# A change to a kernel

A Trainium2 kernel in raw Bass. Each change is traced through the code before it is run; then its result is given, and at the end why.

## The inputs

From the reference program:

~~~python
D_MODEL = 2048
BATCH = 1
SEQ = 256
DEPTH = 1
MEM_LEN = 256
ATTN_HEADS = 8
HEAD_DIM = 128
ATTN_WIDTH = ATTN_HEADS * HEAD_DIM
CONV_WIDTH = D_MODEL // 2
MIX_WIDTH = ATTN_WIDTH + CONV_WIDTH
IN_WIDTH = 3 * ATTN_WIDTH + 3 * CONV_WIDTH
CONV_K = 3
MOBA_BLOCK = 256
MOBA_TOPK = 3
Q_CHUNK = 16
XATTN_HEADS = 4
XATTN_HEAD_DIM = 128
XATTN_WIDTH = XATTN_HEADS * XATTN_HEAD_DIM
D_FF = ((int(8 * D_MODEL / 3) + 255) // 256) * 256
RMS_EPS = 1e-6
NEG = -1e30
kernel_name = "hymba_moba_shortconv_macaron"
_drawn_inputs = setup_inputs
def setup_inputs(seed: int = 0) -> dict:
    key = jax.random.key(seed)
    ks = jax.random.split(key, 24)
    L, D, F = DEPTH, D_MODEL, D_FF
    nrm = lambda k, shape, fan_in: jax.random.normal(k, shape, jnp.float32) * (fan_in ** -0.5)
    gain = lambda k, shape: 1.0 + 0.02 * jax.random.normal(k, shape, jnp.float32)
    return {
        "x": jax.random.normal(ks[0], (BATCH, SEQ, D), jnp.float32),
        "mem": jax.random.normal(ks[1], (BATCH, MEM_LEN, D), jnp.float32),
        "ffn1_norm": gain(ks[2], (L, D)),
        "ffn1_w_gate": nrm(ks[3], (L, D, F), D),
        "ffn1_w_up": nrm(ks[4], (L, D, F), D),
        "ffn1_w_down": nrm(ks[5], (L, F, D), F),
        "mix_norm": gain(ks[6], (L, D)),
        "w_in": nrm(ks[7], (L, D, IN_WIDTH), D),
        "conv_w": nrm(ks[8], (L, CONV_K, CONV_WIDTH), CONV_K),
        "attn_out_norm": gain(ks[9], (L, ATTN_WIDTH)),
        "conv_out_norm": gain(ks[10], (L, CONV_WIDTH)),
        "w_out": nrm(ks[11], (L, MIX_WIDTH, D), MIX_WIDTH),
        "xattn_norm": gain(ks[12], (L, D)),
        "mem_norm": gain(ks[13], (L, D)),
        "xattn_w_q": nrm(ks[14], (L, D, XATTN_WIDTH), D),
        "xattn_w_kv": nrm(ks[15], (L, D, 2 * XATTN_WIDTH), D),
        "xattn_w_o": nrm(ks[16], (L, XATTN_WIDTH, D), XATTN_WIDTH),
        "ffn2_norm": gain(ks[17], (L, D)),
        "ffn2_w_gate": nrm(ks[18], (L, D, F), D),
        "ffn2_w_up": nrm(ks[19], (L, D, F), D),
        "ffn2_w_down": nrm(ks[20], (L, F, D), F),
        "final_norm": gain(ks[21], (D,)),
    }
def setup_inputs(seed=0):
    import zlib
    import numpy as np
    out = dict(_drawn_inputs(seed))
    spreads = {}
    factors = {'ffn1_norm': 4.814,
     'attn_out_norm': 5.751,
     'conv_out_norm': 5.818,
     'xattn_norm': 8.0,
     'mem_norm': 8.0,
     'ffn2_norm': 8.0,
     'final_norm': 2.763}
    for name, (base, spread) in spreads.items():
        noise = np.random.default_rng([zlib.crc32(name.encode()), seed]).standard_normal(out[name].shape)
        drawn = base * np.exp(spread * noise) if base else spread * noise
        out[name] = __import__('jax').numpy.asarray(drawn.astype(out[name].dtype))
    for name, factor in factors.items():
        out[name] = (out[name] * factor).astype(out[name].dtype)
    return out
~~~

## The kernel

This version passes the check below. Parts that the changes do not touch are left out, as marked.

~~~python
def build_program(nc, x, mem, gains, final_gain, ffn1_gate, ffn1_up, ffn1_down, w_in, w_out,
                  xattn_q, xattn_kv, xattn_o, ffn2_gate, ffn2_up, ffn2_down, out):
    import concourse.bass as bass
    from concourse import mybir
    from contextlib import ExitStack
    f32, f32r = mybir.dt.float32, mybir.dt.float32r
    ALU, ACT, AX = mybir.AluOpType, mybir.ActivationFunctionType, mybir.AxisListType
    P = 128
    S, D = x.shape
    F = ffn1_gate.shape[1]
    NB = 512
    TT = S // P
    KC = NB // P
    DK = D // P
    DB = D // NB
    FB = F // NB
    AH = w_in.shape[1] // 6 // P
    XH = xattn_q.shape[1] // P
    AW = AH * P
    CT = AW // P
    SCALE = float(P) ** -0.5
    EPS = 1e-6
    NEG = -1e30
    G_FFN1, G_MIX, G_MEM, G_X, G_FFN2 = (DK * j for j in range(5))
    G_ATT = 5 * DK
    G_CONV = G_ATT + AH
    G_TAPS = G_CONV + CT
    N_FFN1, N_MIX, N_MEM, N_X, N_FFN2, N_FINAL, N_ATT, N_CONV = range(8)
    LEAD, RING = 2, 3
    PERIOD = 3 * DB
    STEPS = FB - 1
    C_FFN1 = 0
# ... lines 33 to 35 left out
    C_MIX = C_MEMV + DB
    MIX_UNITS = w_in.shape[1] // NB
    C_OUTC = C_MIX + MIX_UNITS * DB
    C_OUTA = C_OUTC + 2 * DB
    C_XQ = C_OUTA + 2 * DB
    C_XO = C_XQ + DB
    C_FFN2 = C_XO + DB
    C_DOWN2 = C_FFN2 + 2 * DB + PERIOD * STEPS
    CHUNKS = C_DOWN2 + DB
    C_HEADS = C_OUTC - DB
    Q_X = 0
    Q_MEM = Q_X + 2 * DB
    Q_T1 = Q_MEM + 2 * DB
    Q_MIX = Q_T1 + 2 * FB
    Q_XN = Q_MIX + 2 * DB
    Q_N2 = Q_XN + 2 * DB
    Q_T2 = Q_N2 + 2 * DB
# ... lines 53 to 55 left out
    with ctx:
        at = [(nc.sbuf_base + 31) // 32 * 32]
        def place(name, shape, dt=f32, offset=None):
            size = 2 if dt == mybir.dt.bfloat16 else 4
            for n in shape[1:]:
                size *= n
            if offset is None:
                offset = at[0]
                at[0] += (size + 31) // 32 * 32
            return nc.alloc_sbuf_tensor_at(name, shape, dt, offset=offset)
        w_raw = place("w_raw", [P, RING, KC, NB])
        w_hi = place("w_hi", [P, RING, KC, NB], f32r)
        w_lo = place("w_lo", [P, RING, KC, NB], f32r)
        h = place("h", [P, TT, D])
        nt_hi = place("nt_hi", [P, DK, S], f32r)
        nt_lo = place("nt_lo", [P, DK, S], f32r)
# ... lines 72 to 76 left out
        ones = place("ones", [P, P])
        mask = place("mask", [P, 3, P])
        gain = place("gain", [P, G_TAPS + 3 * CT])
        squares = place("squares", [P, 8, TT, DB])
        var = place("var", [P, 8, TT])
        root = place("root", [P, 8, TT])
        rinv0 = place("rinv0", [P, 8, TT])
        newt = place("newt", [P, 8, TT])
        newt2 = place("newt2", [P, 8, TT])
        rstd = place("rstd", [P, 8, TT])
        xscale = place("xscale", [P, TT])
        HN = AH + XH
# ... lines 89 to 92 left out
        base = at[0]
        KB = 1024
# ... lines 95 to 100 left out
        cu = place("cu", [P, CT, S], offset=base)
        v = place("v", [P, TT, AW], offset=base)
        co = place("co", [P, CT, S], offset=base + 8 * KB)
        sq_a = place("sq_a", [P, AH, S], offset=base + 8 * KB)
        qT = place("qT", [P, AH, S], offset=base + 16 * KB)
        qxT = place("qxT", [P, XH, S], offset=base + 16 * KB)
        kT = place("kT", [P, AH, S], offset=base + 24 * KB)
        pr = place("pr", [P, 2, TT, S], offset=base + 32 * KB)
        pT = place("pT", [P, 2, TT * S], offset=base + 36 * KB)
# ... lines 110 to 115 stand in the diff
        tbank = [ctx.enter_context(nc.psum_tensor(f"tbank{b}", [P, NB], f32)) for b in range(2)]
        hbank = [pair[2][:, 0:NB], pair[2][:, NB:2 * NB], tbank[0][:, :], tbank[1][:, :]]
        def sem(name):
            return ctx.enter_context(nc.semaphore(name))
        x_in = [sem(f"x_in{d}") for d in range(DB)]
        mem_in = sem("mem_in")
        gain_in = sem("gain_in")
        gbc_in = sem("gbc_in")
        consts = sem("consts")
        raw_in = [sem(f"raw_in{s}") for s in range(RING)]
        hi_ready = sem("hi_ready")
        lo_ready = sem("lo_ready")
        chunk_done = sem("chunk_done")
        t_put = sem("t_put")
        t_hi = sem("t_hi")
        t_lo = sem("t_lo")
        gate_ready = sem("gate_ready")
        hidden_ready = sem("hidden_ready")
        h_ready = sem("h_ready")
        sq_ready = sem("sq_ready")
        var_ready = sem("var_ready")
        root_ready = sem("root_ready")
        rstd_ready = sem("rstd_ready")
# ... lines 139 to 144 stand in the diff
        tap_ready = sem("tap_ready")
        co_ready = sem("co_ready")
        co_hi = sem("co_hi")
        co_lo = sem("co_lo")
        qk_ready = sem("qk_ready")
# ... lines 150 to 156 stand in the diff
        p_ready = sem("p_ready")
        pT_put = sem("pT_put")
        pT_ready = sem("pT_ready")
        o_put = sem("o_put")
        o_hi = sem("o_hi")
# ... lines 162 to 164 left out
        GATE_PAIR, UP_PAIR = 0, 1
        DOWN_PAIRS = [2, 0, 1, 2]
        MEMK_PAIR, DOWN1_PAIRS, MEMV_PAIR = 0, [2, 1, 0, 2], 1
        XQ_PAIR = 0
        DOWN2_PAIRS = [0, 1, 2, 0]
# ... lines 170 to 174 left out
        def _(sp):
            def load(c, i, w, row, col):
                if c >= RING:
                    sp.wait_ge(lo_ready, chunks_to((c, i), 1 - RING))
                src = w[row, col].rearrange("(k p) n -> p k n", p=P)
                sp.dma_start(w_raw[:, c % RING], src).then_inc(raw_in[c % RING], 16)
            def rows(c):
                return slice(c * NB, (c + 1) * NB)
            def ffn_loads(c0, gate, up, down):
                for k in range(DB):
# ... lines 185 to 192 stand in the diff
                                     ).then_inc(mem_in, 16)
                for k in range(DB):
                    load(c0 + DB + k, 0, up, rows(k), rows(0))
# ... lines 196 to 224 left out
            sp.wait_ge(o_lo, HN)
            sp.dma_start(gbc[:, :], final_gain.partition_broadcast(P)).then_inc(gbc_in, 16)
# ... lines 227 to 229 left out
            for t in range(TT):
                for e in range(2):
                    n += 1
                    sp.wait_ge(y_ready, n)
                    cols = slice(e * D // 2, (e + 1) * D // 2)
                    sp.dma_start(out[t * P:(t + 1) * P, cols], h[:, t, cols]).then_inc(y_out, 16)
            sp.wait_ge(y_out, 16 * n)
        @block.gpsimd
        def _(pool):
            nc.gpsimd.memset(ones[:, :], 1.0).then_inc(consts, 1)
            nc.gpsimd.memset(mask[:, :, :], 0.0).then_inc(consts, 1)
            pool.wait_ge(consts, 2)
            nc.gpsimd.affine_select(out=ident[:, :], in_=ones[:, :], compare_op=ALU.is_equal, fill=0.0,
                                    base=0, pattern=[[-1, P]], channel_multiplier=1).then_inc(consts, 1)
            for b in (0, 2):
                nc.gpsimd.affine_select(out=mask[:, b, :], in_=mask[:, b, :], compare_op=ALU.is_ge, fill=NEG,
                                        base=0, pattern=[[-1, P]], channel_multiplier=1).then_inc(consts, 1)
        CONSTS = 5
        @block.tensor
# ... lines 249 to 290 stand in the diff
                    pe.wait_ge(t_lo, q - 1 + 2 * i)
                for j in range(2):
                    for t in range(TT):
# ... lines 294 to 297 left out
            def prep(q0, d, src=None):
                for b in range(2):
                    transpose_bank(q0 + 2 * d + b, 0, h if src is None else src, d * KC + 2 * b)
# ... lines 301 to 303 left out
            def prep_h(q0, d, adds):
                pe.wait_ge(h_ready, adds)
                prep(q0, d)
            def spread_rstd(n):
                pe.wait_ge(diag_ready, n)
                for t in range(TT):
                    last = nc.tensor.matmul(tbank[0][:, t * P:(t + 1) * P], ones[:, :], diag[:, t],
# ... lines 311 to 320 stand in the diff
                if hd >= 4:
                    pe.wait_ge(o_lo, hd - 3)
                if hd < AH:
# ... lines 324 to 329 stand in the diff
                last.then_inc(s_put, 1)
            CAUSAL = [(0, 0, 0), (1, 0, P), (1, 1, 2 * P)]
            FULL = [(0, 0, 0), (1, 0, P), (0, 1, 2 * P), (1, 1, 3 * P)]
            def transpose_probs(hd):
                pe.wait_ge(p_ready, hd + 1)
                for t, k, to in (CAUSAL if hd < AH else FULL):
                    last = nc.tensor.transpose(hbank[hd % 4][:, to:to + P],
                                               pr[:, hd % 2, t, k * P:(k + 1) * P], ident[:, :])
                last.then_inc(pT_put, 1)
            def head_out(hd):
                pe.wait_ge(pT_ready, hd + 1)
                b, t = hbank[hd % 4], pT[:, hd % 2]
                if hd < AH:
                    cols = slice(hd * P, (hd + 1) * P)
                    nc.tensor.matmul(b[:, 0:P], v[:, 0, cols], t[:, 0:P], start=True, stop=True)
                    nc.tensor.matmul(b[:, P:S], v[:, 0, cols], t[:, P:S], start=True, stop=False)
                    last = nc.tensor.matmul(b[:, P:S], v[:, 1, cols], t[:, S:S + P], start=False, stop=True)
                else:
                    cols = slice((hd - AH) * P, (hd - AH + 1) * P)
                    nc.tensor.matmul(b[:, 0:S], vx[:, 0, cols], t[:, 0:S], start=True, stop=False)
                    last = nc.tensor.matmul(b[:, 0:S], vx[:, 1, cols], t[:, S:2 * S], start=False, stop=True)
                last.then_inc(o_put, 1)
            def ffn_unit(c0, i, p, waits=None):
                for k in range(DB):
                    if waits:
                        waits(k)
                    tokens_chunk(c0 + k, i, p, NT, k * KC, k == 0, k == DB - 1)
                    yield k
            def ffn_down(c0, i, q, pairs):
                pe.wait_ge(t_lo, q + 2 + 2 * i)
                for d in range(DB):
                    tokens_chunk(c0 + d, i, pairs[d], AT, 0, True, True)
                    yield d
            def drained(steps):
                for _ in steps:
                    pass
            def ffn_loop(c0, q0):
                with pe.Fori(0, STEPS) as i:
                    drained(ffn_unit(c0, i, GATE_PAIR))
                    pe.wait_ge(hidden_ready, hidden_base[0] + 1 + i)
                    transpose_hidden(q0, i)
                    drained(ffn_unit(c0 + DB, i, UP_PAIR))
                    drained(ffn_down(c0 + 2 * DB, i, q0, DOWN_PAIRS))
                pe.wait_ge(hidden_ready, hidden_base[0] + FB)
                transpose_hidden(q0 + 2 * STEPS)
# ... lines 375 to 387 stand in the diff
                prep(Q_MEM, k, m)
            ffn_loop(C_FFN1 + 2 * DB, Q_T1)
            for k in columns_unit(C_MEMK, MEMK_PAIR, MT):
                if k == 1:
                    pe.wait_ge(t_lo, Q_MIX)
# ... lines 393 to 398 left out
            for k in range(DB):
# ... lines 400 to 402 left out
                if k == 1:
                    pe.wait_ge(t_lo, Q_MIX + 2 * DB)
                    spread_rstd(2)
            pe.wait_ge(t_lo, Q_MIX + 2 * DB)
# ... lines 407 to 420 left out
            for u, (_, kind, j) in enumerate(mix_units):
                c0, p = C_MIX + u * DB, u % 2
                if kind == "v":
                    for k in range(DB):
                        tokens_chunk(c0 + k, 0, p, NT, k * KC, k == 0, k == DB - 1)
                        if c0 + k >= C_HEADS:
                            head_insert(c0 + k - C_HEADS)
# ... lines 428 to 435 stand in the diff
                for e in range(2):
                    c = C_OUTC + 2 * d + e
                    tokens_chunk(c, 0, p, MT, AH + e * KC, e == 0, e == 1)
# ... lines 439 to 465 stand in the diff
                if d > 0:
                    prep_h(Q_N2, d - 1, DB * (FB + 2) + d)
            for k in ffn_unit(C_FFN2, 0, GATE_PAIR, lambda k: pe.wait_ge(t_lo, Q_N2 + 2 * k + 2)):
                if k == 0:
# ... lines 470 to 485 stand in the diff
            def bank_out(q, i, dst, k0, g=None):
                act.wait_ge(t_put, q + 1 + 2 * i)
                src = tbank[q % 2]
# ... lines 489 to 495 left out
            def prep_out(q0, d, dst, g):
                for b in range(2):
                    bank_out(q0 + 2 * d + b, 0, dst, d * KC + 2 * b, g)
# ... lines 499 to 516 stand in the diff
                    act.wait_ge(hidden_ready, b)
                for t in range(TT):
                    last = nc.scalar.activation(silu_g[:, t], pair[GATE_PAIR][:, t * NB:(t + 1) * NB], ACT.Silu,
# ... lines 520 to 529 left out
            def head_exp(hd):
                act.wait_ge(s_bias, hd + 1)
                b = hbank[hd % 4]
                if hd < AH:
                    parts = [(0, b[:, 0:P], P), (1, b[:, P:P + S], S)]
                else:
                    parts = [(t, b[:, t * S:(t + 1) * S], S) for t in range(TT)]
                if hd >= 2:
                    act.wait_ge(pT_put, hd - 1)
                for t, s, n in parts:
                    last = nc.scalar.activation(pr[:, hd % 2, t, 0:n], s, ACT.Exp, bias=sbias[:, hd, t:t + 1],
                                                scale=SCALE if hd < AH else xscale[:, t:t + 1],
                                                accum_out=ssum[:, hd, t:t + 1])
                last.then_inc(p_exp, 1)
            def head_probs_out(hd):
                act.wait_ge(pT_put, hd + 1)
                if hd >= 2:
                    act.wait_ge(o_put, hd - 1)
                n = S + P if hd < AH else 2 * S
                nc.scalar.copy(pT[:, hd % 2, 0:n], hbank[hd % 4][:, 0:n]).then_inc(pT_ready, 1)
            def head_out(hd):
                act.wait_ge(o_put, hd + 1)
                if hd < AH:
                    nc.scalar.activation(sq_a[:, hd, :], hbank[hd % 4][:, 0:S], ACT.Square)
                    nc.scalar.activation(mt_hi[:, hd, :], hbank[hd % 4][:, 0:S], ACT.Identity,
                                         scale=gain[:, G_ATT + hd:G_ATT + hd + 1]).then_inc(o_hi, 1)
                else:
                    nc.scalar.copy(mt_hi[:, hd - AH, :], hbank[hd % 4][:, 0:S]).then_inc(o_hi, 1)
            def head_post(slot):
                if 2 <= slot < AH + 2:
                    head_out(slot - 2)
                if 1 <= slot < AH + 1:
                    head_probs_out(slot - 1)
# ... lines 563 to 576 stand in the diff
                if k == 2:
                    square_root(N_FFN1)
                if k == DB - 1:
# ... lines 580 to 592 left out
            for d in range(DB):
# ... lines 594 to 596 left out
                act.wait_ge(h_ready, DB * (FB - 1) + d + 1)
# ... lines 598 to 609 left out
            for u, (_, kind, j) in enumerate(mix_units):
                c0, p = C_MIX + u * DB, u % 2
                for k in range(DB):
# ... lines 613 to 623 left out
                    if k == DB - 1 and kind == "b":
# ... lines 625 to 629 left out
                        nc.scalar.activation(cu[:, j * KC:(j + 1) * KC, :], co[:, j * KC:(j + 1) * KC, :],
                                             ACT.Square).then_inc(co_hi, 1)
# ... lines 632 to 650 left out
            for d in range(DB):
# ... lines 652 to 655 left out
                act.wait_ge(h_ready, DB * (FB + 1) + d + 1)
                square_sums(N_X, d, h)
            for k in range(DB):
                split(C_XQ + k + LEAD)
# ... lines 660 to 676 stand in the diff
                    prep_out(Q_N2, d - 1, nt_hi, G_FFN2)
                act.wait_ge(h_ready, DB * (FB + 2) + d + 1)
                square_sums(N_FFN2, d, h)
# ... lines 680 to 688 left out
            for k in range(DB):
                split(C_FFN2 + DB + k + LEAD)
            ffn_loop(C_FFN2 + 2 * DB, Q_T2, FB)
# ... lines 692 to 700 stand in the diff
            norms = [0]
            def own(ins, signal=None, value=None):
                if signal is None:
                    steps[0] += 1
                    signal, value = dve_step, steps[0]
                ins.then_inc(signal, 1)
                dve.wait_ge(signal, value)
# ... lines 708 to 713 stand in the diff
            def chunk_over(c, i=0):
                dve.wait_ge(chunk_done, chunks_to((c, i), 1))
            def bank_out(q, i, hi, lo, k0, g=None):
                dve.wait_ge(t_hi, q + 1 + 2 * i)
                src = tbank[q % 2]
# ... lines 719 to 726 left out
                last.then_inc(t_lo, 1)
            def prep_out(q0, d, hi, lo, g):
                for b in range(2):
                    bank_out(q0 + 2 * d + b, 0, hi, lo, d * KC + 2 * b, g)
# ... lines 731 to 754 stand in the diff
                    for t in range(TT):
                        last = nc.vector.tensor_scalar(diag[:, t], ident[:, :], rstd[:, norm, t:t + 1], None,
                                                       ALU.mult)
                    last.then_inc(diag_ready, 1)
            def add_to_h(c, i, d, p, scale):
                chunk_over(c, i)
                cols = slice(d * NB, (d + 1) * NB)
                if isinstance(scale, float):
                    nc.vector.scalar_tensor_tensor(
                        h[:, :, cols], pair[p][:, :].rearrange("p (t n) -> p t n", t=TT), scale, h[:, :, cols],
                        ALU.mult, ALU.add).then_inc(h_ready, 1)
                else:
# ... lines 767 to 770 left out
                    last.then_inc(h_ready, 1)
# ... lines 772 to 780 left out
            def ffn_loop(c0, q0, b0):
                with dve.Fori(0, STEPS) as i:
                    for k in range(PERIOD):
                        split(c0 + k + LEAD, i)
                        if k == DB - 1:
                            hidden_out(q0, i)
                        if k == 2 * DB - 1:
                            hidden_block(c0 + k, i, b0 + 1 + i)
# ... lines 789 to 794 stand in the diff
                return which[:, :].unsqueeze(1).to_broadcast([P, KC, S])
            def head_bias(hd):
                dve.wait_ge(s_put, hd + 1)
                b = hbank[hd % 4]
                if hd < AH:
# ... lines 800 to 803 left out
                    nc.vector.tensor_scalar(sbias[:, hd], smax[:, hd], -SCALE, None, ALU.mult).then_inc(s_bias, 1)
                else:
                    own(nc.vector.reduce_max(smax[:, hd], b[:, 0:2 * S].rearrange("p (t s) -> p t s", t=TT), AX.X))
                    nc.vector.scalar_tensor_tensor(sbias[:, hd], smax[:, hd], -1.0, xscale[:, :],
                                                   ALU.mult, ALU.mult).then_inc(s_bias, 1)
            def head_probs(hd):
                dve.wait_ge(p_exp, hd + 1)
                own(nc.vector.reciprocal(sinv[:, hd], ssum[:, hd]))
                for t in range(TT):
                    n = P if (hd < AH and t == 0) else S
                    last = nc.vector.tensor_scalar(pr[:, hd % 2, t, 0:n], pr[:, hd % 2, t, 0:n],
                                                   sinv[:, hd, t:t + 1], None, ALU.mult)
                last.then_inc(p_ready, 1)
            def head_out(hd):
                dve.wait_ge(o_hi, hd + 1)
                if hd < AH:
                    nc.vector.scalar_tensor_tensor(mt_lo[:, hd, :], hbank[hd % 4][:, 0:S],
                                                   gain[:, G_ATT + hd:G_ATT + hd + 1], mt_hi[:, hd, :],
                                                   ALU.mult, ALU.subtract).then_inc(o_lo, 1)
                else:
                    nc.vector.tensor_tensor(mt_lo[:, hd - AH, :], hbank[hd % 4][:, 0:S], mt_hi[:, hd - AH, :],
                                            ALU.subtract).then_inc(o_lo, 1)
            def head_post(slot):
                if slot < AH:
                    head_bias(slot)
                if 2 <= slot < AH + 2:
                    head_out(slot - 2)
# ... lines 831 to 844 stand in the diff
                split(C_FFN1 + DB + k + LEAD)
                prep_out(Q_MEM, k, mt_hi, mt_lo, G_MEM)
            hidden_block(C_FFN1 + 2 * DB - 1, 0, 0)
# ... lines 848 to 857 left out
            nc.vector.tensor_tensor(kxT[:, :, :], columns_of(MEMK_PAIR), over_rms(rb),
                                    ALU.mult).then_inc(memk_ready, 1)
# ... lines 860 to 872 left out
                    own(nc.vector.tensor_tensor(rb2[:, :], rb[:, :], rb[:, :], ALU.mult))
            for u, (_, kind, j) in enumerate(mix_units):
                c0, p, blk = C_MIX + u * DB, u % 2, slice(j * KC, (j + 1) * KC)
# ... lines 876 to 881 stand in the diff
                        head_post(c - C_HEADS)
                if kind != "v":
                    chunk_over(c0 + DB - 1)
                if kind == "c":
                    own(nc.vector.tensor_tensor(cu[:, blk, :], columns_of(p), over_rms(rb2), ALU.mult))
                if kind == "u":
                    nc.vector.tensor_tensor(cu[:, blk, :], columns_of(p), cu[:, blk, :],
                                            ALU.mult).then_inc(cu_ready, 1)
# ... lines 890 to 898 left out
                if kind == "b":
                    own(nc.vector.tensor_tensor(cu[:, blk, :], columns_of(p), over_rms(rb), ALU.mult))
                    nc.vector.tensor_tensor(co[:, blk, :], co[:, blk, :], cu[:, blk, :],
                                            ALU.mult).then_inc(co_ready, 1)
                    dve.wait_ge(co_hi, j + 1)
# ... lines 904 to 909 left out
                if kind in ("q", "k"):
                    nc.vector.tensor_tensor((qT if kind == "q" else kT)[:, blk, :], columns_of(p), over_rms(rb),
                                            ALU.mult).then_inc(qk_ready, 1)
            for d in range(DB):
                for e in range(2):
# ... lines 915 to 920 stand in the diff
            for d in range(DB):
                for e in range(2):
# ... lines 923 to 927 left out
            for k in range(DB):
                split(C_XQ + k + LEAD)
                if k == 0:
                    prep_out(Q_XN, DB - 1, nt_hi, nt_lo, G_X)
                    rms(N_X, D, 4 * TT * DB)
# ... lines 933 to 945 stand in the diff
                if d > 0:
                    prep_out(Q_N2, d - 1, nt_hi, nt_lo, G_FFN2)
# ... lines 948 to 953 left out
            for k in range(DB):
                split(C_FFN2 + DB + k + LEAD)
# ... lines 956 to 968 stand in the diff
                                                   gbc[:, cols], ALU.mult, ALU.mult).then_inc(y_ready, 1)
def kernel(**inputs):
# ... lines 971 to 978 left out
    gains = np.concatenate([features(inputs[n]) for n in (
# ... lines 980 to 997 left out
~~~

## The check

Each version is built for the chip and then run in the instruction-level simulator with its race detector on. The run must end, and the outputs must be finite and agree with the reference within bounds. A version can fail by a data race, a semaphore race, a deadlock, NaN or inf, wrong values, a read of memory that it has not written, or a refusal by the build. The simulator fills memory that was never written with NaN and refuses most reads of bytes that still belong to an earlier tile. The race detector takes semaphore waits and drains, with what follows from them, as order. Queue order serves between TensorE's matmuls and transposes, except in the row-tile case below; on another engine it does not order a compute instruction's write after an earlier compute instruction's read, whatever the distance. It also counts as data races, when nothing orders them, two engines on one PSUM bank and 32-partition quadrant, reads included; two matmuls from different row tiles of one tiling mode into one bank and quadrant; and two Pool instructions in which different Q7 cores both read or both write the same 16 partitions, the cores being counted from each operand's start partition. A wait on an engine's compute instruction covers its earlier compute instructions. Most reads of SBUF or PSUM bytes last written under another tensor's name are refused, padding included.

## Change 1, to the kernel above

~~~diff
--- before.py
+++ after.py
@@ -110,6 +110,8 @@
         diag = place("diag", [P, TT, P], offset=base + 32 * KB)
         rb = place("rb", [P, S], offset=base + 33 * KB)
         rb2 = place("rb2", [P, S], offset=base + 34 * KB)
+        sqsum_c = place("sqsum_c", [P, S], offset=base + 35 * KB)
+        sqsum_a = place("sqsum_a", [P, S], offset=base + 24 * KB)
         junk = place("junk", [P, NB], mybir.dt.bfloat16, offset=base + 40 * KB)
         assert base + 41 * KB <= nc.sbuf_usable_end, (base + 41 * KB, nc.sbuf_usable_end)
         pair = [ctx.enter_context(nc.psum_tensor(f"pair{p}", [P, 2 * NB], f32)) for p in range(3)]
@@ -139,6 +141,7 @@
         diag_ready = sem("diag_ready")
         rb_put = sem("rb_put")
         rb_ready = sem("rb_ready")
+        sqsum_ready = sem("sqsum_ready")
         ss_put = sem("ss_put")
         dve_step = sem("dve_step")
         cu_ready = sem("cu_ready")
@@ -150,7 +153,11 @@
         v_ready = sem("v_ready")
         memk_ready = sem("memk_ready")
         memv_ready = sem("memv_ready")
+        qx_put = sem("qx_put")
         qx_ready = sem("qx_ready")
+        first_hi = sem("first_hi")
+        first_lo = sem("first_lo")
+        token_put = sem("token_put")
         s_put = sem("s_put")
         s_bias = sem("s_bias")
         p_exp = sem("p_exp")
@@ -185,8 +192,6 @@
                     if c0 == 0:
                         sp.dma_start(h[:, :, rows(k)], x[:, rows(k)].rearrange("(t p) n -> p t n", p=P)
                                      ).then_inc(x_in[k], 16)
-                        if k == 0:
-                            sp.dma_start(gain[:, :], gains).then_inc(gain_in, 16)
                     load(c0 + k, 0, gate, rows(k), rows(0))
                     if c0 == 0 and k == DB - 1:
                         sp.dma_start(m[:, :, :], mem.rearrange("(t p) n -> p t n", p=P)
@@ -249,42 +254,37 @@
         def _(pe):
             def operand_ready(c, i):
                 pe.wait_ge(lo_ready, chunks_to((c, i), 1))
+            def tokens_tile(c, p, left, k0, k, t, first, last):
+                o, s = pair[p][:, t * NB:(t + 1) * NB], c % RING
+                l_hi = left[0][:, k0 + k, t * P:(t + 1) * P]
+                l_lo = left[1][:, k0 + k, t * P:(t + 1) * P]
+                nc.tensor.matmul(o, l_hi, w_hi[:, s, k], start=first and k == 0, stop=False)
+                nc.tensor.matmul(o, l_hi, w_lo[:, s, k], start=False, stop=False)
+                return nc.tensor.matmul(o, l_lo, w_hi[:, s, k], start=False, stop=last and k == KC - 1)
             def tokens_chunk(c, i, p, left, k0, first, last):
                 operand_ready(c, i)
-                s = c % RING
                 for k in range(KC):
                     for t in range(TT):
-                        o = pair[p][:, t * NB:(t + 1) * NB]
-                        l_hi = left[0][:, k0 + k, t * P:(t + 1) * P]
-                        l_lo = left[1][:, k0 + k, t * P:(t + 1) * P]
-                        a, z = first and k == 0, last and k == KC - 1
-                        nc.tensor.matmul(o, l_hi, w_hi[:, s, k], start=a, stop=False)
-                        nc.tensor.matmul(o, l_hi, w_lo[:, s, k], start=False, stop=False)
-                        done = nc.tensor.matmul(o, l_lo, w_hi[:, s, k], start=False, stop=z)
+                        done = tokens_tile(c, p, left, k0, k, t, first, last)
                 done.then_inc(chunk_done, 1)
-            def columns_chunk(c, p, right, first, last):
+            def columns_tile(c, p, right, k0, k, j, first, last):
+                o, s, cols = pair[p][:, j * S:(j + 1) * S], c % RING, slice(j * P, (j + 1) * P)
+                nc.tensor.matmul(o, w_hi[:, s, k, cols], right[0][:, k0 + k],
+                                 start=first and k == 0 and j % 2 == 0, stop=False, skip_group_check=True)
+                nc.tensor.matmul(o, w_lo[:, s, k, cols], right[0][:, k0 + k], start=False, stop=False,
+                                 skip_group_check=True)
+                return nc.tensor.matmul(o, w_hi[:, s, k, cols], right[1][:, k0 + k], start=False,
+                                        stop=last and k == KC - 1, skip_group_check=True)
+            def columns_chunk(c, p, right, k0, first, last):
                 operand_ready(c, 0)
-                s = c % RING
                 for k in range(KC):
                     for j in range(KC):
-                        o = pair[p][:, j * S:(j + 1) * S]
-                        cols = slice(j * P, (j + 1) * P)
-                        kk = right[2] + k
-                        a = first and k == 0 and j % 2 == 0
-                        z = last and k == KC - 1
-                        nc.tensor.matmul(o, w_hi[:, s, k, cols], right[0][:, kk], start=a, stop=False,
-                                         skip_group_check=True)
-                        nc.tensor.matmul(o, w_lo[:, s, k, cols], right[0][:, kk], start=False, stop=False,
-                                         skip_group_check=True)
-                        done = nc.tensor.matmul(o, w_hi[:, s, k, cols], right[1][:, kk], start=False, stop=z,
-                                                skip_group_check=True)
+                        done = columns_tile(c, p, right, k0, k, j, first, last)
                 done.then_inc(chunk_done, 1)
             NT, MT, AT = (nt_hi, nt_lo), (mt_hi, mt_lo), (at_hi, at_lo)
-            def columns_unit(c0, p, right, waits=None):
+            def columns_unit(c0, p, right):
                 for k in range(DB):
-                    if waits:
-                        waits(k)
-                    columns_chunk(c0 + k, p, (*right, k * KC), k == 0, k == DB - 1)
+                    columns_chunk(c0 + k, p, right, k * KC, k == 0, k == DB - 1)
                     yield k
             def transpose_bank(q, i, src, cols):
                 if q >= 2:
@@ -311,10 +311,10 @@
                                             start=True, stop=True)
                 last.then_inc(rb_put, 1)
             def sum_squares(sq, n):
+                pe.wait_ge(sqsum_ready, n)
                 for t in range(TT):
-                    for k in range(n):
-                        last = nc.tensor.matmul(hbank[0][:, t:t + 1], sq[:, k, t * P:(t + 1) * P],
-                                                ones[:, 0:1], start=(k == 0), stop=(k == n - 1))
+                    last = nc.tensor.matmul(hbank[0][:, t:t + 1], sq[:, t * P:(t + 1) * P],
+                                            ones[:, 0:1], start=True, stop=True)
                 last.then_inc(ss_put, 1)
             def scores(hd):
                 b = hbank[hd % 4]
@@ -324,6 +324,7 @@
                     nc.tensor.matmul(b[:, 0:P], qT[:, hd, 0:P], kT[:, hd, 0:P], start=True, stop=True)
                     last = nc.tensor.matmul(b[:, P:P + S], qT[:, hd, P:S], kT[:, hd, :], start=True, stop=True)
                 else:
+                    pe.wait_ge(qx_ready, hd - AH + 1)
                     for t in range(TT):
                         last = nc.tensor.matmul(b[:, t * S:(t + 1) * S], qxT[:, hd - AH, t * P:(t + 1) * P],
                                                 kxT[:, hd - AH, :], start=True, stop=True)
@@ -375,13 +376,23 @@
                 hidden_base[0] += FB
             hidden_base = [0]
             pe.wait_ge(consts, CONSTS)
-            for d in range(2):
+            def prep_x(d):
                 pe.wait_ge(x_in[d], 16)
                 prep(Q_X, d)
-            for k in ffn_unit(C_FFN1, 0, GATE_PAIR, lambda k: pe.wait_ge(t_lo, Q_X + 2 * k + 2)):
-                if k < 2:
-                    pe.wait_ge(x_in[2 + k], 16)
-                    prep(Q_X, 2 + k)
+            prep_x(0)
+            pe.wait_ge(t_lo, Q_X + 2)
+            for k in range(KC):
+                pe.wait_ge(*((first_lo, k + 1) if k < KC - 1 else (lo_ready, 1)))
+                for t in range(TT):
+                    done = tokens_tile(0, GATE_PAIR, NT, 0, k, t, True, False)
+                if k == KC // 2 - 1:
+                    prep_x(1)
+            done.then_inc(chunk_done, 1)
+            for k in range(1, DB):
+                if k + 1 < DB:
+                    prep_x(k + 1)
+                pe.wait_ge(t_lo, Q_X + 2 * k + 2)
+                tokens_chunk(C_FFN1 + k, 0, GATE_PAIR, NT, k * KC, False, k == DB - 1)
             for k in ffn_unit(C_FFN1 + DB, 0, UP_PAIR):
                 if k == 0:
                     pe.wait_ge(mem_in, 16)
@@ -428,8 +439,7 @@
                 else:
                     for k in columns_unit(c0, p, NT):
                         if (kind, j, k) == ("q", 0, 1):
-                            pe.wait_ge(co_hi, 2)
-                            sum_squares(cu, CT)
+                            sum_squares(sqsum_c, 1)
             pe.wait_ge(co_lo, 2)
             for d in range(DB):
                 p = d % 2
@@ -439,27 +449,39 @@
                     head_insert(c - C_HEADS)
                     if c == C_OUTA - 2:
                         pe.wait_ge(o_lo, AH)
-                        sum_squares(sq_a, AH)
+                        sum_squares(sqsum_a, 2)
             for d in range(DB):
                 p = d % 2
                 for e in range(2):
                     tokens_chunk(C_OUTA + 2 * d + e, 0, p, MT, e * KC, e == 0, e == 1)
                     if d > 0 and e == 0:
                         prep_h(Q_XN, d - 1, DB * (FB + 1) + d)
-            for k in columns_unit(C_XQ, XQ_PAIR, NT, lambda k: pe.wait_ge(t_lo, Q_XN + 2 * k + 2)):
+            for k in range(DB - 1):
+                pe.wait_ge(t_lo, Q_XN + 2 * k + 2)
+                columns_chunk(C_XQ + k, XQ_PAIR, NT, k * KC, k == 0, False)
                 if k == 0:
                     prep_h(Q_XN, DB - 1, DB * (FB + 2))
-            pe.wait_ge(qx_ready, 1)
             pe.wait_ge(memk_ready, 1)
             pe.wait_ge(memv_ready, 1)
             pe.wait_ge(var_ready, 5)
-            for hd in range(AH, HN):
-                scores(hd)
-            for hd in range(AH, HN):
-                transpose_probs(hd)
-                if hd > AH:
-                    head_out(hd - 1)
-            head_out(HN - 1)
+            pe.wait_ge(t_lo, Q_XN + 2 * DB)
+            operand_ready(C_XO - 1, 0)
+            for j in range(XH):
+                for k in range(KC):
+                    done = columns_tile(C_XO - 1, XQ_PAIR, NT, (DB - 1) * KC, k, j, False, True)
+                done.then_inc(qx_put if j < XH - 1 else chunk_done, 1)
+                if j > 0 and j < XH - 1:
+                    scores(AH + j - 1)
+            transpose_probs(AH)
+            scores(AH + 2)
+            transpose_probs(AH + 1)
+            scores(AH + 3)
+            head_out(AH)
+            transpose_probs(AH + 2)
+            head_out(AH + 1)
+            transpose_probs(AH + 3)
+            head_out(AH + 2)
+            head_out(AH + 3)
             pe.wait_ge(o_lo, HN)
             for d in range(DB):
                 tokens_chunk(C_XO + d, 0, DOWN_PAIRS[d], MT, 0, True, True)
@@ -470,16 +492,29 @@
                     prep_h(Q_N2, DB - 1, DB * (FB + 3))
             drained(ffn_unit(C_FFN2 + DB, 0, UP_PAIR))
             ffn_loop(C_FFN2 + 2 * DB, Q_T2)
-            drained(ffn_down(C_DOWN2, 0, Q_T2 + 2 * STEPS, DOWN2_PAIRS))
+            pe.wait_ge(t_lo, Q_T2 + 2 * STEPS + 2)
+            for d in range(DB - 1):
+                tokens_chunk(C_DOWN2 + d, 0, DOWN2_PAIRS[d], AT, 0, True, True)
+            operand_ready(CHUNKS - 1, 0)
+            for t in range(TT):
+                for k in range(KC):
+                    done = tokens_tile(CHUNKS - 1, DOWN2_PAIRS[DB - 1], AT, 0, k, t, True, True)
+                done.then_inc(token_put if t == 0 else chunk_done, 1)
         @block.scalar
         def _(act):
             sums = [0]
+            act.dma_start(gain[:, :], gains).then_inc(gain_in, 16)
             def split(c, i=0):
-                if c >= CHUNKS:
+                if isinstance(c, int) and c >= CHUNKS:
                     return
                 act.wait_ge(raw_in[c % RING], 16 * (c // RING + 1) + 16 * PERIOD // RING * i)
                 if c >= RING:
                     act.wait_ge(chunk_done, chunks_to((c, i), 1 - RING))
+                if c == 0:
+                    for k in range(KC - 1):
+                        nc.scalar.copy(w_hi[:, 0, k], w_raw[:, 0, k]).then_inc(first_hi, 1)
+                    nc.scalar.copy(w_hi[:, 0, KC - 1], w_raw[:, 0, KC - 1]).then_inc(hi_ready, 1)
+                    return
                 nc.scalar.copy(w_hi[:, c % RING], w_raw[:, c % RING]).then_inc(hi_ready, 1)
             def chunk_over(c, i=0):
                 act.wait_ge(chunk_done, chunks_to((c, i), 1))
@@ -499,18 +534,18 @@
             def hidden_out(q, i=0):
                 for b in range(2):
                     bank_out(q + b, i, at_hi, 2 * b)
-            def square_sums(norm, d, src):
-                for t in range(TT):
+            def square_sums(norm, d, src, tiles=range(TT)):
+                for t in tiles:
                     if sums[0] >= 1:
                         act.wait_ge(sq_ready, sums[0])
                     nc.scalar.activation(junk[:, :], src[:, t, d * NB:(d + 1) * NB], ACT.Square,
                                          accum_out=squares[:, norm, t, d:d + 1]).then_inc(sq_ready, 1)
                     sums[0] += 1
             roots = [0]
-            def square_root(norm):
+            def square_root(norm, tiles=slice(0, TT)):
                 roots[0] += 1
                 act.wait_ge(var_ready, roots[0])
-                nc.scalar.activation(root[:, norm], var[:, norm], ACT.Sqrt).then_inc(root_ready, 1)
+                nc.scalar.activation(root[:, norm, tiles], var[:, norm, tiles], ACT.Sqrt).then_inc(root_ready, 1)
             def gate_out(c, i, b):
                 chunk_over(c, i)
                 if not (isinstance(b, int) and b == 0):
@@ -563,14 +598,16 @@
                 if slot < AH:
                     head_exp(slot)
             act.wait_ge(gain_in, 16)
-            for d in range(2):
-                prep_out(Q_X, d, nt_hi, G_FFN1)
-            for c in range(LEAD):
-                split(c)
+            prep_out(Q_X, 0, nt_hi, G_FFN1)
+            split(0)
+            prep_out(Q_X, 1, nt_hi, G_FFN1)
+            split(1)
+            prep_out(Q_X, 2, nt_hi, G_FFN1)
             for k in range(DB):
                 split(C_FFN1 + k + LEAD)
+                if k == 0:
+                    prep_out(Q_X, DB - 1, nt_hi, G_FFN1)
                 if k < 2:
-                    prep_out(Q_X, 2 + k, nt_hi, G_FFN1)
                     for d in (2 * k, 2 * k + 1):
                         act.wait_ge(x_in[d], 16)
                         square_sums(N_FFN1, d, h)
@@ -660,17 +697,28 @@
                 if k == 0:
                     prep_out(Q_XN, DB - 1, nt_hi, G_X)
                     square_root(N_X)
-            chunk_over(C_XO - 1)
-            nc.scalar.copy(qxT[:, :, :], pair[XQ_PAIR][:, :].rearrange("p (k s) -> p k s", k=XH)).then_inc(qx_ready, 1)
-            for hd in range(AH, HN):
-                head_exp(hd)
-                if hd > AH:
-                    head_probs_out(hd - 1)
-                if hd > AH + 1:
-                    head_out(hd - 2)
-            head_probs_out(HN - 1)
-            head_out(HN - 2)
-            head_out(HN - 1)
+            def queries_out(j):
+                if j < XH - 1:
+                    act.wait_ge(qx_put, j + 1)
+                else:
+                    chunk_over(C_XO - 1)
+                nc.scalar.copy(qxT[:, j, :], pair[XQ_PAIR][:, j * S:(j + 1) * S]).then_inc(qx_ready, 1)
+            queries_out(0)
+            queries_out(1)
+            head_exp(AH)
+            queries_out(2)
+            head_exp(AH + 1)
+            queries_out(3)
+            head_probs_out(AH)
+            head_exp(AH + 2)
+            head_probs_out(AH + 1)
+            head_exp(AH + 3)
+            head_out(AH)
+            head_probs_out(AH + 2)
+            head_out(AH + 1)
+            head_probs_out(AH + 3)
+            head_out(AH + 2)
+            head_out(AH + 3)
             for d in range(DB):
                 split(C_XO + d + LEAD)
                 if d > 0:
@@ -692,9 +740,13 @@
             hidden_out(Q_T2 + 2 * STEPS)
             for d in range(DB):
                 split(C_DOWN2 + d + LEAD)
-                act.wait_ge(h_ready, DB * (2 * FB + 2) + d + 1)
-                square_sums(N_FINAL, d, h)
-            square_root(N_FINAL)
+                if d < DB - 1:
+                    act.wait_ge(h_ready, DB * (2 * FB + 2) + d + 1)
+                    square_sums(N_FINAL, d, h)
+            for t in range(TT):
+                act.wait_ge(h_ready, DB * (2 * FB + 3) + t)
+                square_sums(N_FINAL, DB - 1, h, [t])
+                square_root(N_FINAL, slice(t, t + 1))
         @block.vector
         def _(dve):
             steps = [0]
@@ -708,6 +760,12 @@
             def split(c, i=0):
                 if c >= CHUNKS:
                     return
+                if c == 0:
+                    for k in range(KC):
+                        dve.wait_ge(*((first_hi, k + 1) if k < KC - 1 else (hi_ready, 1)))
+                        nc.vector.tensor_tensor(w_lo[:, 0, k], w_raw[:, 0, k], w_hi[:, 0, k],
+                                                ALU.subtract).then_inc(first_lo if k < KC - 1 else lo_ready, 1)
+                    return
                 dve.wait_ge(hi_ready, chunks_to((c, i), 1))
                 nc.vector.tensor_tensor(w_lo[:, c % RING], w_raw[:, c % RING], w_hi[:, c % RING],
                                         ALU.subtract).then_inc(lo_ready, 1)
@@ -731,24 +789,24 @@
             def hidden_out(q, i=0):
                 for b in range(2):
                     bank_out(q + b, i, at_hi, at_lo, 2 * b)
-            def rms(norm, width, sums=None, puts=None, spread=False):
+            def rms(norm, width, sums=None, puts=None, spread=False, ts=slice(0, TT)):
                 if sums is not None:
                     dve.wait_ge(sq_ready, sums)
-                    own(nc.vector.reduce_sum(newt[:, norm], squares[:, norm], AX.X))
-                    src = newt[:, norm]
+                    own(nc.vector.reduce_sum(newt[:, norm, ts], squares[:, norm, ts], AX.X))
+                    src = newt[:, norm, ts]
                 else:
                     dve.wait_ge(ss_put, puts)
                     src = hbank[0][:, 0:TT]
                 norms[0] += 1
-                nc.vector.tensor_scalar(var[:, norm], src, 1.0 / width, EPS, ALU.mult,
+                nc.vector.tensor_scalar(var[:, norm, ts], src, 1.0 / width, EPS, ALU.mult,
                                         ALU.add).then_inc(var_ready, 1)
                 dve.wait_ge(root_ready, norms[0])
                 dve.wait_ge(var_ready, norms[0])
-                own(nc.vector.reciprocal(rinv0[:, norm], root[:, norm]))
-                own(nc.vector.tensor_tensor(newt2[:, norm], rinv0[:, norm], rinv0[:, norm], ALU.mult))
-                own(nc.vector.scalar_tensor_tensor(root[:, norm], newt2[:, norm], -0.5, var[:, norm],
+                own(nc.vector.reciprocal(rinv0[:, norm, ts], root[:, norm, ts]))
+                own(nc.vector.tensor_tensor(newt2[:, norm, ts], rinv0[:, norm, ts], rinv0[:, norm, ts], ALU.mult))
+                own(nc.vector.scalar_tensor_tensor(root[:, norm, ts], newt2[:, norm, ts], -0.5, var[:, norm, ts],
                                                    ALU.mult, ALU.mult))
-                nc.vector.scalar_tensor_tensor(rstd[:, norm], root[:, norm], 1.5, rinv0[:, norm],
+                nc.vector.scalar_tensor_tensor(rstd[:, norm, ts], root[:, norm, ts], 1.5, rinv0[:, norm, ts],
                                                ALU.add, ALU.mult).then_inc(rstd_ready, 1)
                 dve.wait_ge(rstd_ready, norms[0])
                 if spread:
@@ -789,6 +847,9 @@
                         if k >= 2 * DB:
                             d = k - 2 * DB
                             add_to_h(c0 + k, i, d, DOWN_PAIRS[d], 0.5)
+            def sum_tiles(dst, sq):
+                nc.vector.reduce_sum(dst[:, :], sq[:, :, :].rearrange("p k s -> p s k"),
+                                     AX.X).then_inc(sqsum_ready, 1)
             def columns_of(p):
                 return pair[p][:, :].rearrange("p (k s) -> p k s", k=KC)
             def over_rms(which):
@@ -831,14 +892,15 @@
                 if slot < AH:
                     head_probs(slot)
             dve.wait_ge(gain_in, 16)
-            for d in range(2):
-                prep_out(Q_X, d, nt_hi, nt_lo, G_FFN1)
-            for c in range(LEAD):
-                split(c)
+            prep_out(Q_X, 0, nt_hi, nt_lo, G_FFN1)
+            split(0)
+            prep_out(Q_X, 1, nt_hi, nt_lo, G_FFN1)
+            split(1)
+            prep_out(Q_X, 2, nt_hi, nt_lo, G_FFN1)
             for k in range(DB):
                 split(C_FFN1 + k + LEAD)
-                if k < 2:
-                    prep_out(Q_X, 2 + k, nt_hi, nt_lo, G_FFN1)
+                if k == 0:
+                    prep_out(Q_X, DB - 1, nt_hi, nt_lo, G_FFN1)
                 if k == 2:
                     rms(N_FFN1, D, TT * DB)
             for k in range(DB):
@@ -876,6 +938,8 @@
                 for k in range(DB):
                     c = c0 + k
                     split(c + LEAD)
+                    if (kind, j, k) == ("q", 0, 0):
+                        sum_tiles(sqsum_c, cu)
                     if (kind, j, k) == ("q", 0, 1):
                         rms(N_CONV, CT * P, puts=1)
                     if c >= C_HEADS:
@@ -915,6 +979,9 @@
                     c = C_OUTC + 2 * d + e
                     split(c + LEAD)
                     head_post(c - C_HEADS)
+                    if c == C_OUTA - 3:
+                        dve.wait_ge(o_hi, AH)
+                        sum_tiles(sqsum_a, sq_a)
                     if c == C_OUTA - 2:
                         rms(N_ATT, AW, puts=2)
                 add_to_h(c, 0, d, d % 2, rstd[:, N_CONV])
@@ -933,13 +1000,11 @@
                     own(nc.vector.tensor_scalar(xscale[:, :], rstd[:, N_X], SCALE, None, ALU.mult))
             for hd in range(AH, HN):
                 head_bias(hd)
-                if hd > AH:
-                    head_probs(hd - 1)
-                if hd > AH + 1:
-                    head_out(hd - 2)
-            head_probs(HN - 1)
-            head_out(HN - 2)
-            head_out(HN - 1)
+                if hd == HN - 1:
+                    head_out(AH)
+                head_probs(hd)
+            for hd in range(AH + 1, HN):
+                head_out(hd)
             for d in range(DB):
                 split(C_XO + d + LEAD)
                 add_to_h(C_XO + d, 0, d, DOWN_PAIRS[d], 1.0)
@@ -956,13 +1021,20 @@
             hidden_block(C_FFN2 + 2 * DB - 1, 0, FB)
             ffn_loop(C_FFN2 + 2 * DB, Q_T2, FB)
             hidden_out(Q_T2 + 2 * STEPS)
-            for d in range(DB):
+            for d in range(DB - 1):
                 split(C_DOWN2 + d + LEAD)
                 add_to_h(C_DOWN2 + d, 0, d, DOWN2_PAIRS[d], 0.5)
-            rms(N_FINAL, D, 6 * TT * DB)
             dve.wait_ge(gbc_in, 16)
-            dve.wait_ge(h_ready, DB * (2 * FB + 3))
             for t in range(TT):
+                if t == 0:
+                    dve.wait_ge(token_put, 1)
+                else:
+                    chunk_over(CHUNKS - 1)
+                cols = slice((DB - 1) * NB, D)
+                own(nc.vector.scalar_tensor_tensor(
+                    h[:, t, cols], pair[DOWN2_PAIRS[DB - 1]][:, t * NB:(t + 1) * NB], 0.5, h[:, t, cols],
+                    ALU.mult, ALU.add), h_ready, DB * (2 * FB + 3) + t)
+                rms(N_FINAL, D, 6 * TT * DB - TT + 1 + t, ts=slice(t, t + 1))
                 for e in range(2):
                     cols = slice(e * D // 2, (e + 1) * D // 2)
                     nc.vector.scalar_tensor_tensor(h[:, t, cols], h[:, t, cols], rstd[:, N_FINAL, t:t + 1],
~~~

### Trace

1. Hunks in order.
- Allocation: `sqsum_c` at base+35K and `sqsum_a` at base+24K, 1 KiB each.
- New semaphores: `sqsum_ready`, `qx_put`, `first_hi`, `first_lo`, `token_put`.
- SP: the `gain` load leaves this queue.
- PE: `tokens_tile` and `columns_tile` are factored out. `sum_squares` becomes one matmul per t. `scores` waits on `qx_ready`. The first FFN chunk runs per k. The last XQ chunk (`C_XO - 1`) runs per j. The last down chunk runs per t.
- ACT: the `gain` DMA, a pieced split 0, tile arguments for sums and roots, `queries_out(j)`, and a final loop per t.
- DVE: a pieced split 0, `rms(..., ts=)`, `sum_tiles`, a reordered cross-attention loop, and a tail per t.

2. Sizes. S=256, P=128, TT=2, NB=512, KC=4, D=2048, DB=4, AH=8, XH=4, HN=12. `pair[p]` is 1024 fp32 per partition, which is two 2 KiB banks: columns 0:512 and 512:1024. `hbank` 0 and 1 are the banks of pair 2; `hbank` 2 and 3 are the tbanks.

3. `sqsum_c`. Its bytes, base+35K to 36K, are the last KiB of `pr`, that is `pr[:, 1, 1]`. `diag`, `rb` and `rb2` end at 35K. DVE writes it at (q,0,0) from `cu`, after its own `dve.wait_ge(co_hi, j + 1)` in the b units. PE waits `sqsum_ready` 1 and reads it, and rms then waits `ss_put` 1. Head 1 writes `pr[1]` only from `head_exp(1)`, after `s_bias` 2, which follows later PE scores. The order of `mix_units` is in unseen lines; with b before q, as the earlier `co_hi, 2` wait at (q,0,1) also needed, nothing overlaps.

4. `sqsum_a`. Its bytes are the first KiB of `kT`. DVE waits `o_hi` 8 at c = C_OUTA-3. ACT's head 7 output follows PE's head 7, and every score is before that, so the `kT` reads are over. PE reads under `sqsum_ready` 2, with `o_lo` at 8, so `hbank[0]` is free. A reduction over `"p k s -> p s k"` keeps partitions in dim 0. Both matmul operands are fp32 in SBUF. This use is ordered by `dve.wait_ge(o_hi, AH)`.

5. The start: does the new order lock?
- PE `prep_x(0)` puts t_put 1,2. ACT and DVE drain them to t_lo 2.
- ACT split 0 gives `first_hi` 1..3, then `hi_ready` 1. DVE gives `first_lo` 1..3, then `lo_ready` 1.
- PE at k=0,1 needs `first_lo` 1,2. It then issues q=2,3 (t_lo 1,2 reached). At k=2 it needs 3, and at k=3 it needs `lo_ready` 1. `chunk_done` becomes 1.
- k=1: `prep_x(2)` needs t_lo 3,4, which come from prep_out 1 after split 0. Chunk 1 needs t_lo 4 and `lo_ready` 2.
- k=2: `prep_x(3)`, then t_lo 6. k=3: t_lo 8.
- ACT's split 3 waits `chunk_done` 1, which is already there.
No cycle. SP issues x3 before the weight load 3 that waits on `lo_ready`, so `x_in[3]` cannot be blocked either.

6. `gain` on ACT's queue: both consumers wait `gain_in` 16 before the first scaled bank. ACT issues the DMA itself before waiting.

7. Last XQ chunk. PE runs:
`for j in range(XH): for k in range(KC): done = columns_tile(...)`, then `done.then_inc(qx_put if j < XH - 1 else chunk_done, 1)`, with scores only when `j > 0 and j < XH - 1`.
ACT runs `act.wait_ge(qx_put, j + 1)`, then `nc.scalar.copy(qxT[:, j, :], pair[XQ_PAIR][:, j * S:(j + 1) * S])`.
Which banks do these touch? XQ_PAIR is 0.
- j=0: columns 0:256, first bank.
- j=1: columns 256:512, the same first bank.
- j=2: columns 512:768, second bank.
- j=3: columns 768:1024, the same second bank.

8. Run it. The fourth matmul group of j=0 increments `qx_put` to 1. ACT may start reading pair 0 columns 0:256. PE goes to j=1: at j=0 the scores condition is false, and `columns_tile` has no wait. Its 12 matmuls write columns 256:512, in the same 2 KiB bank and all four quadrants. Does anything make PE wait for `qx_ready` 1 before j=1? The first `qx_ready` wait is in `scores(AH)`, after all of j=1 has been issued. Does anything make ACT wait for j=1? `queries_out(0)` needs only `qx_put` 1, and j=1 signals 2. So an ACT read and PE writes in one bank and quadrant are unordered in both directions. Disjoint columns do not help: the Trainium skill's PSUM page puts the collision at bank × quadrant, whatever the address, between TensorE writes and ScalarE reads. This is a finding.

9. The second bank. ACT's `queries_out(2)` starts after `qx_put` 3. PE, after j=2, runs `scores(9)`, which waits `qx_ready` 2, not 3. Then j=3 writes columns 768:1024 while the copy of 512:768 may run. The same fault recurs. The pair j=1 read against j=2 writes is in different banks and is clean.

10. Cross heads, for a lock. PE: scores 8 (qx_ready 1), scores 9 (2), j=3, probs 8, scores 10, probs 9, scores 11, out 8. ACT: q0, q1, exp 8, q2, exp 9, q3, probs_out 8, exp 10, and so on. DVE: bias 8, probs 8, bias 9, probs 9, bias 10, probs 10, bias 11, out 8, probs 11. DVE's out 8 needs `o_hi` 9, from ACT's out 8, which waits for PE out 8 (`pT_ready` 9) and stands behind `exp(11)`; DVE's bias 11 comes before its out 8. `exp(10)` waits `pT_put` 9, from probs 8. `exp(11)` waits `pT_put` 10, from probs 9, issued before scores 11. Everything advances.

11. The tail. `h_ready` before the last add is DB*(2FB+3)-1; the two `own` calls bring it to DB*(2FB+3)+t, and ACT waits on the same values. Squares before it total 6*8-2=46; rms waits 47, then 48. Roots and norms each advance once per t. PE's t=0 and t=1 tiles are in different banks of pair 0, so DVE's read of t=0 against PE's t=1 writes is clean. Reuse of pair 0 after d=0 is covered: `lo_ready` for the last chunk follows DVE's add for d=0.

12. Weighing. The start, the sums and the tail all close. The XQ chunk leaves PE's j=1 writes and ACT's copy of j=0 in one bank with no semaphore path either way. The absence holds on every schedule and nothing earlier stops the run. The forecast is a data race, first at `queries_out(0)` against the j=1 tile, and again at j=2 against j=3.

Verdict before the run: it fails with a data race (chance of passing: 4 in 100).

### Result

The version failed with a data race.

~~~text
PsumBankConflict: PSUM bank conflict (core 0): Activation READ(pair0) and the earlier PE WRITE(pair0) both use PSUM bank 0, partitions 0-31, and nothing orders them: the earlier instruction is PE instruction #6408 and engine Activation is only synchronized with PE instructions through #6396.
Prior Instruction I-4502 :  PE Matmult out=[dt.float32@pair0_set+256:[[1024, 128], [1, 256]]] in=[dt.float32r@nt_lo_54_set+3840:[[4096, 128], [1, 256]], dt.float32r@w_hi_50_set+1664:[[6144, 128], [1, 128]]] start_tensor_calc=False stop_tensor_calc=True tile_size=(128, 128) tile_position=(0, 0)  update:S[qx_put]++1
Current Instruction I-6069 : ACT TensorCopy wait:S[qx_put]>=1 out=[dt.float32@qxT_86_set:[[1024, 128], [1, 256]]] in=[dt.float32@pair0_set:[[1024, 128], [1, 256]]]  update:S[qx_ready]++1
~~~

## Trying a fix

Steps 8 and 9 found it: PE #6408, writing `pair0_set+256`, is the last j=1 matmul, while `qx_put` 1 covers only #6396, the last of j=0. ACT's copy must await both tiles of its bank; its wait is the narrowest place, for both banks.

~~~diff
--- before.py
+++ after.py
@@ -699,6 +699,6 @@
                     square_root(N_X)
             def queries_out(j):
-                if j < XH - 1:
-                    act.wait_ge(qx_put, j + 1)
+                if j < NB // S:
+                    act.wait_ge(qx_put, NB // S)
                 else:
                     chunk_over(C_XO - 1)
~~~

Copies 0 and 1 now wait for `qx_put` 2, copies 2 and 3 for `chunk_done` from j=3, so no PE write remains in the bank read. The risk is a deadlock: PE reaches j=3 after `scores(AH + 1)`, which needs `qx_ready` 2, and ACT supplies that before `queries_out(2)`. `exp(AH)` needs only the first scores. The third `qx_put` increment follows the counted ones. The other new waits close, so a hidden fault in left-out lines is the remaining doubt. Chance of passing: 90 in 100.

The patched version passed the check.

The pass confirms that one wait per bank cures the race, at j=2 against j=3 as well, where `chunk_over(C_XO - 1)` before copy 2 stands in for `qx_put` 3; the patched version was not run on a chip. It gives up copying j=0 while j=1 is computed, and j=2 while j=3 is. Copy 1 may still overlap the j=2 matmuls; copy 0 may not, since `scores(AH)` makes PE wait for `qx_ready` 1 before them. Making the copy wait is not the only order that would do: a PE wait for the copy before the bank's second tile would also keep the two apart. The j=0 and j=2 signals no longer release a copy by themselves.

## Why change 1 failed

The rule is in the message and in the Trainium skill's PSUM page: a TensorE write and a ScalarE read on one bank and quadrant collide, disjoint columns included. That page records an error and wrong read data on the chip when they overlap, so the results could be wrong on a chip too, if the copy and the matmuls overlap in time (not run). Before the change, one copy of all queries after `chunk_over(C_XO - 1)` kept the two apart.

The trace in hindsight. The forecast was right, and step 8 decided it. The message reports only the place of step 8; the patched version orders that of step 9 as well. Step 3 leans on `mix_units`, which is left out. The patched version keeps the start, the square sums and the tail as the change wrote them, so its pass settles those doubts for the simulator.

To carry over. When a single PSUM hand-off is cut into pieces so that another engine reads early, work out each piece's 2 KiB bank and its quadrants, and check that semaphores put every TensorE write to that bank and quadrant either before the read or after it, whichever columns it writes.
